# A change to a kernel

A Trainium2 kernel in raw Bass. Each change is traced through the code before it is run; then its result is given, and at the end why.

## The inputs

From the reference program:

~~~python
D_MODEL = 1024
BATCH = 1
SEQ = 128
DEPTH = 2
DEC_BATCH = 1
DEC_SEQ = 256
PAST_LEN = 128
GRID_W = 64
GROUP_W = D_MODEL // 4
HEAD_DIM = 64
MIX_W = 4 * GROUP_W
CONV_W = GROUP_W
MLA_HEADS = GROUP_W // HEAD_DIM
MLA_NOPE = HEAD_DIM
MLA_ROPE = HEAD_DIM // 2
MLA_V = HEAD_DIM
Q_LORA = D_MODEL // 4
KV_LORA = D_MODEL // 8
RET_HEADS = GROUP_W // HEAD_DIM
RET_DK = HEAD_DIM
RET_DV = HEAD_DIM
RET_CHUNK = 64
POOL_WINDOWS = (2, 4, 8, 16)
POOL_GROUPS = 4
POOL_CH = GROUP_W // POOL_GROUPS
PEER_HEADS = 8
PEER_N_KEYS = 128
PEER_EXPERTS = PEER_N_KEYS * PEER_N_KEYS
PEER_TOPK = 16
PEER_QDIM = 128
PEER_HALF = PEER_QDIM // 2
ROPE_BASE = 10000.0
AXIS_PAIRS = MLA_ROPE // 4
Q_BLOCK = 128
TOKEN_BLOCK = 128
EPS = 1e-6
OFF_MLA = 3 * CONV_W
OFF_RET = OFF_MLA + Q_LORA + KV_LORA + MLA_ROPE
OFF_POOL = OFF_RET + 4 * GROUP_W
IN_COLS = OFF_POOL + GROUP_W
kernel_name = 'hybrid_diffusion_prefix_step'
~~~

The reference program's inputs, by name, type and shape:

~~~text
x_prompt: float32 [1, 128, 1024]
x_sample: float32 [1, 256, 1024]
cache_mla_ckv: float32 [1, 2, 128, 128]
cache_mla_krope: float32 [1, 2, 128, 32]
state_ret: float32 [1, 2, 2, 4, 64, 64]
c: float32 [1, 1024]
c_ctx: float32 [1024]
w_mod: float32 [2, 1024, 6144]
b_mod: float32 [2, 6144]
norm1: float32 [2, 1024]
norm2: float32 [2, 1024]
w_in: float32 [2, 1024, 2464]
conv_w: float32 [2, 3, 256]
mla_q_norm: float32 [2, 256]
mla_w_uq: float32 [2, 256, 4, 96]
mla_kv_norm: float32 [2, 128]
mla_w_uk: float32 [2, 128, 4, 64]
mla_w_uv: float32 [2, 128, 4, 64]
ret_decay_logit: float32 [2, 2, 4]
pool_w: float32 [2, 4, 64, 64]
pool_scale: float32 [2, 256]
w_out: float32 [2, 1024, 1024]
peer_w_q: float32 [2, 1024, 1024]
peer_subkeys: float32 [2, 8, 2, 128, 64]
peer_u: float32 [2, 16384, 1024]
peer_v: float32 [2, 16384, 1024]
norm_f: float32 [1024]
~~~

## The kernel

This version passes the check below. Parts that the changes do not touch are left out, as marked.

~~~python
from contextlib import ExitStack
import numpy as np
import concourse.bass as bass
from concourse import mybir
F32 = mybir.dt.float32
U32 = mybir.dt.uint32
ALU = mybir.AluOpType
ACT = mybir.ActivationFunctionType
AX = mybir.AxisListType.X
P = 128
D = 1024
DC = D // P
DEPTH = 2
SEQ = 128
DEC = 256
PAST = 128
GROUP_W = D // 4
HD = 64
HEADS = GROUP_W // HD
ROPE = HD // 2
QK = HD + ROPE
Q_LORA = D // 4
KV_LORA = D // 8
GRID_W = 64
WINDOWS = (2, 4, 8, 16)
EPS = 1e-6
SM_SCALE = float(QK) ** -0.5
K_SCALE = float(HD) ** -0.5
OFF_MLA = 3 * GROUP_W
OFF_RET = OFF_MLA + Q_LORA + KV_LORA + ROPE
OFF_POOL = OFF_RET + 4 * GROUP_W
LAT = Q_LORA + KV_LORA + ROPE
PEER_H = 8
N_KEYS = 128
EXPERTS = N_KEYS * N_KEYS
TOPK = 16
PICKS = PEER_H * TOPK
LOWEST = -3.0e38
G = 4
U_SLOTS = G + 4
V_SLOTS = G + 3
NG = PICKS // G
DIAGS = 4
TAIL = 2
SEARCH_AHEAD = 4
IN_FIRST = 1
IN_SECOND, IN_THIRD = 5, 6
HEAD_MODS = [(0, 10), (0, 11), (1, 0)]
FIRST_BLOCKS = 5
ROW_US, ADD_US, DOTS_US = 2.1, 1.3, 5.4
HANDOVER_US = 0.5
PACE_US = 9.6
TILES = [[0], [1, 2], [3], [4, 5]]
STREAM = [0, 1, 0, 1]
LAYER = [0, 0, 1, 1]
M_OF = [0, 1, 1, 2, 3, 3]
XBUF = [0, 1, 2, 0, 1, 2]
H2BUF = [0, 0, 1, 0, 0, 1]
PROJ = [[0], [1, 2], [4, 3], [5]]
POS = [0, 0, 1, 1, 0, 1]
SH1, SC1, G1, SH2, SC2, G2 = range(6)
SEARCHED = [[(0, 2), (2, 4), (4, 8)]] + [[(0, 4), (4, 8)]] * 5
SCORED = [[(0, 1), (2, 3)]] + [[(0, 1, 2, 3)]] * 5
QUERY_PARTS = {0: [("qw", 0), ("qt", 0), ("qw", 1), ("qt", 1)], 2: [("qw", 0), ("qw", 1), ("qt", 0), ("qt", 1)]}
def nk_of(m):
    return 1 if STREAM[m] == 0 else 3
def projection(m):
    ts = PROJ[m]
    got = [("zm", t) for t in ts] + [("wide", m, "conv", t) for t in ts]
    for old, new in (("conv", "mixed"), ("mixed", "qk")):
        for t in ts:
            got += [("turn", m, old, t), ("wide", m, new, t)]
    for t in ts:
        got += [("turn", m, "qk", t), ("rvg", t)]
    return got
PARTS = ["conv", "mixed", "qk"]
TURNED = {"conv": 4, "mixed": 2, "qk": 4}
def staged(m, part, t):
    return (PARTS.index(part) * len(PROJ[m]) + PROJ[m].index(t)) % 4
def beats(stage):
# ... lines 81 to 83 left out
    if kind in ("logs", "rms"):
        return [(1, [])]
    if kind == "modrow":
        return [(7, [("modrow", *a)])]
    if kind == "modcol":
        return [(1, [("modcol", *a)])]
    if kind == "modscale":
        return [(1, [])]
# ... lines 92 to 95 left out
    if kind == "ln":
        got = [(4, []), (3, [("xnT", *a, b) for b in range(2)])]
        return got + ([(3, [("h2tok", a[1], b) for b in range(2)])] if a[0] == 2 else [])
    if kind == "score":
        return [(4 / len(half), [("s", a[0], b) for b in half]) for half in SCORED[a[0]]]
    if kind == "topk":
        h0, h1 = SEARCHED[a[0]][a[1]]
        got = [(3.3, [])] * 5 + [(1.6, [])] + [(2.4, [])] * 5 + [(1.7, [])] + [(1.5, [])] * 6 + [(1.6, [])]
        return [(w * (h1 - h0 + 1) / 5, banks) for w, banks in got]
    if kind == "gatey":
        return [(2, [("gate", 2, a[0], b) for b in range(2)])]
    if kind == "finish":
        return [(4, [])] + ([(4, [])] if a[0] >= 3 else [])
    m = a[0]
# ... lines 110 to 112 left out
    if kind == "mla":
        got = [(3, [])] * nt
        got += [(2, ([("ctxT", m)] if STREAM[m] and t == ts[0] else []) + [("latT", t)]) for t in ts]
        for t in ts:
            got += [(3, [("q", t)]), (2, [("qT", t)])]
# ... lines 118 to 125 left out
        got = [(1, [("inn", m, 0, i) for i in range(nt)])]
# ... lines 127 to 142 left out
    got = [(w, 0.0) for w, _ in beats(stage)]
# ... lines 144 to 153 left out
        got[0] = (0.0, 2.4)
    elif kind == "finish":
        got = [(0.0, 4.2)] + [(0.0, 3.5)] * (n - 1)
    elif kind == "out":
        got = [got[0]] + [(w, 1.4) for w, _ in got[1:]]
# ... lines 159 to 179 left out
        got = [(p + HANDOVER_US, v + HANDOVER_US) for p, v in got]
    return got
def shares(pe, dve):
    return min((max(PACE_US, pe + ROW_US * (G - n), dve + DOTS_US + ADD_US * n), n) for n in range(G))
# ... lines 184 to 202 left out
def announced(stage):
# ... lines 204 to 222 left out
    elif kind == "ln":
        if a != [1, 1] and a != [1, 2]:
            yield ("sumsq", ("ln", *a))
            yield ("std", ("ln", *a))
        yield ("xn", tuple(a))
        yield ("hT", tuple(a))
        if a[0] == 2:
            yield from (("h2", (a[1], b)) for b in range(2))
# ... lines 231 to 275 left out
    elif kind == "q":
        if len(TILES[a[0]]) == 1:
            yield from (("query_row", (a[0], b)) for b in range(2))
        yield from (("qp", (a[0], h)) for h in range(PEER_H))
    elif kind == "score":
        yield from (("scores", (a[0], b)) for b in range(4))
    elif kind == "topk":
        yield from [("gate_arg", tuple(a)), ("gate_exp", tuple(a)), ("picked", tuple(a))]
    elif kind == "finish":
        yield ("y_taken", a[0])
        yield ("updated", a[0])
        if a[0] >= 3:
            yield ("sumsq", ("final", a[0]))
            yield ("std", ("final", a[0]))
            yield ("final", a[0])
def mod_stages(l, js):
    return [(kind, l, j) for j in js for kind in ("modrow", "modcol")]
def woven(names, stages):
    left = {key: [(stage, i) for i in range(len(beats(stage)))] for key, stage in stages.items()}
    return [left[name].pop(0) for name in names.split()]
def mixers(m):
    one = "mla ret mla ret mla ret mla ret mla ret ret mla ret conv mla mla ret mla pool ret mla pool"
    two = "mla ret mla ret mla mla ret mla ret mla mla ret mla mla mla mla conv mla ret mla pool mla ret mla ret mla pool mla ret mla"
    return woven(one if len(TILES[m]) == 1 else two, {"mla": ("mla", m), "conv": ("conv", m), "ret": ("ret", m), "pool": ("pool", m)})
def queries(m):
    ts = TILES[m]
    if len(ts) == 1:
        got = woven("out out out ln ln", {"out": ("out", m), "ln": ("ln", 2, ts[0])})
    else:
        got = woven("out out out out first out first second second", {"out": ("out", m), "first": ("ln", 2, ts[0]), "second": ("ln", 2, ts[1])})
    return got + [(("q", m), i) for i in range(len(beats(("q", m))))]
def head_end():
    def one(kind, *a):
        return [((kind, *a[:-1]), a[-1])]
    picking = [(("topk", 0, 0), i) for i in range(len(beats(("topk", 0, 0))))]
    got = one('out', 0, 0) + one('out', 0, 1) + one('out', 0, 2) + one('modrow', 0, 10, 0) + one('ln', 2, 0, 0) + one('modrow', 0, 11, 0)
    got += one('ln', 2, 0, 1) + one('modcol', 0, 10, 0) + one('modcol', 0, 11, 0) + one('ln', 1, 2, 0) + one('q', 0, 0) + one('q', 0, 1)
    got += one('score', 0, 0) + one('ln', 1, 2, 1) + one('modrow', 1, 0, 0) + one('q', 0, 2) + one('q', 0, 3) + picking[0:13] + one('score', 0, 1)
    got += one('ln', 2, 0, 2) + one('ln', 1, 1, 0) + one('ln', 1, 1, 1) + picking[13:19] + one('modcol', 1, 0, 0)
    return got
def rows_of(m):
    return [(("ln", 2, t), 2) for t in TILES[m]]
def search(m, t, halves):
    got = [(("score", t), 0)]
    for g in range(halves):
        got += [(("topk", t, g), i) for i in range(len(beats(("topk", t, g))))]
    return got[:4] + rows_of(m) + got[4:]
def beside_search(m, t, g):
    project = [(("in", m), i) for i in range(len(beats(("in", m))))]
    picking = [(("topk", t, g), i) for i in range(len(beats(("topk", t, g))))]
    got, n = [], len(project)
    for k, beat in enumerate(project):
        got += [beat] + picking[len(picking) * k // n:len(picking) * (k + 1) // n]
    return got
def choose(t):
    return [("score", t), ("topk", t, 0), ("topk", t, 1)]
def needs(beat):
    stage, i = beat
    kind, *a = stage
    before = [(stage, i - 1)]
    if kind == "ln":
        which, t = a
        m = M_OF[t]
        if i == 0 and which == 2 and False:
            return [(("out", m), len(TILES[m]) + 1 + TILES[m].index(t))]
        return before
    if kind in ("ret", "pool", "finish"):
        return before
    if kind == "modcol" and False:
        return [(("modrow", *a), 0)]
    if kind == "out" and i == 1:
        return [((name, *a), len(beats((name, *a))) - 1) for name in ("mla", "ret", "pool", "conv")]
    if kind == "q":
        if len(TILES[a[0]]) == 1 and i >= 2:
            return [(stage, i - 2)]
        return [(("ln", 2, t), 1) for t in TILES[a[0]]] if i == 0 else []
    if kind == "score":
        return [(("q", M_OF[a[0]]), len(beats(("q", M_OF[a[0]]))) - 1)]
    if kind == "topk" and i == 0:
        return [(("score", a[0]), len(beats(("score", a[0]))) - 1)]
    if kind == "in":
        key = projection(a[0])[i]
# ... lines 358 to 364 left out
    got = []
    if nt <= i < 2 * nt:
        got = [i - nt]
    elif 2 * nt <= i < 4 * nt:
        got = [i - 1] if i % 2 else [(i - 2 * nt) // 2 + nt, i - 1]
    elif i < 4 * nt + 2 and i >= 4 * nt:
        got = list(range(nt, 2 * nt))
    elif i >= 4 * nt + 2:
        got = [i - 1] + ([4 * nt, 4 * nt + 1] if (i - 4 * nt - 2) % 4 == 0 else [])
    return [(stage, j) for j in got]
def schedule():
    def beats_of(stages):
        return [(w, (stage, i)) for stage in stages for i, (w, _) in enumerate(beats(stage))]
    def side_by_side(stages, others):
        main, side = [(beats(stage)[i][0], (stage, i)) for stage, i in stages], beats_of(others)
        total, n, at, got = sum(w for w, _ in main), len(side), 0, []
        for w, beat in main:
            got.append(beat)
            at += w
            while side and n - len(side) < n * at / total:
                got.append(side.pop(0)[1])
        return got + [beat for _, beat in side]
    def plain(stages):
        return [beat for _, beat in beats_of(stages)]
    def along(t, work):
        work = [(loads(stage)[i], (stage, i)) for stage, i in work]
        def deal(level):
            gaps, left = [[] for _ in range(NG)], list(work)
            for i in range(1, NG - TAIL):
                pe = dve = 0.0
                while left:
                    (p, v), beat = left[0]
                    if gaps[i] and shares(pe + p, dve + v)[0] > level:
                        break
                    if any(other in needs(beat) for other in gaps[i]):
                        break
                    pe, dve = pe + p, dve + v
                    gaps[i].append(left.pop(0)[1])
            return None if left else gaps
        level = shares(0.0, 0.0)[0]
        while deal(level) is None:
            level += 0.1
        got = []
        for i, gap in enumerate(deal(level)):
            got += gap + [("groups", t, i, i + 1)]
        return got
    ln_0 = [beat for _, beat in beats_of([("ln", 1, 0)])]
    order = [beat for _, beat in beats_of([("start", 0)] + mod_stages(0, range(2)))] + ln_0[:1]
    order += [beat for _, beat in beats_of(mod_stages(0, range(2, 4)) + [("modscale", 0, 1)])] + ln_0[1:]
    project_0 = [beat for _, beat in beats_of([("in", 0)])]
    side = [(("mla", 0), 0)] + plain([("logs",), ("decay", 0), ("rms", 1), ("rms", 2), ("keys", 0)])
    order += project_0[:IN_FIRST]
    for k, beat in enumerate(project_0[IN_FIRST:]):
        n = len(project_0) - IN_FIRST
        order += [beat] + side[len(side) * k // n:len(side) * (k + 1) // n]
    order += side_by_side(mixers(0)[1:], mod_stages(0, range(4, 10)) + [("modscale", 0, 2)])
    order += head_end()
    project = [beat for _, beat in beats_of([("in", 1)])]
    order += plain([("topk", 0, 1)])[:SEARCH_AHEAD]
    late, rest = [], project
    for g, n in (1, IN_SECOND), (2, IN_THIRD):
        picking = plain([("topk", 0, g)])
        if g == 1:
            picking = picking[SEARCH_AHEAD:]
        for k in range(n):
            late += [rest.pop(0)] + picking[len(picking) * k // n:len(picking) * (k + 1) // n]
    late += rest
    order += along(0, late + mixers(1) + queries(1) + search(1, 1, 1) + plain([("gatey", 0)]))
    order += along(1, plain([("finish", 0)] + choose(1)[2:] + choose(2) + mod_stages(1, range(1, 12))
                            + [("modscale", 1, 1), ("modscale", 1, 2), ("keys", 1), ("decay", 1), ("gatey", 1)]))
    order += along(2, plain([("finish", 1), ("ln", 1, 4), ("ln", 1, 3), ("in", 2)]) + mixers(2) + queries(2) + search(2, 3, 1)
                   + plain([("gatey", 2)]))
    order += along(3, plain([("finish", 2), ("ln", 1, 5)]) + beside_search(3, 3, 1) + mixers(3) + queries(3) + search(3, 4, 1) + plain([("gatey", 3)]))
    order += along(4, plain([("finish", 3)] + choose(4)[2:] + choose(5) + [("gatey", 4)]))
    order += along(5, plain([("finish", 4), ("gatey", 5)]))
    order += [beat for _, beat in beats_of([("finish", 5)])]
    return order
def vector_share():
    share, pe, dve = {}, 0.0, 0.0
    for what, i, *more in schedule():
        if what == "groups":
            if more[0]:
                share[i, more[0] - 1] = shares(pe, dve)[1]
            if more[1] == NG:
                share[i, more[0]] = 1
            pe = dve = 0.0
        else:
            pe, dve = pe + loads(what)[i][0], dve + loads(what)[i][1]
    return share
VECTOR_SHARE = vector_share()
def on_vector(n):
    return n % G >= G - VECTOR_SHARE[n // PICKS, n % PICKS // G]
VECTOR_ROWS = [0]
for _n in range(len(M_OF) * PICKS):
    VECTOR_ROWS.append(VECTOR_ROWS[-1] + on_vector(_n))
def vector_rows(n):
    return VECTOR_ROWS[n + 1]
def tensor_rows(n):
    return n + 1 - VECTOR_ROWS[n + 1]
def plan():
    ring, taken = 6, 2
    order = schedule()
    bank, place, blocks, value, total = {}, {}, [], {}, {}
    uses, at, size = [0] * ring, 0, ring
    for what, i, *_ in order:
        if what == "groups":
            if size == ring:
# ... lines 472 to 483 left out
    blocks.sort(key=lambda b: place[b[3]])
    return ring, taken, uses, order, bank, blocks, value
def hybrid_step(nc, a, c, outs):
    y_prompt, y_sample, new_ckv, new_krope, new_state = outs
    RING, TAKEN, USES, ORDER, BANK, BLOCKS, VALUE = plan()
    WSLOTS, QUARTERS = 6, 4
    HEAD_SLOTS = WSLOTS + U_SLOTS + V_SLOTS - 1
    LAST_OF_QUARTER = (1, 3, 5)
# ... lines 492 to 503 left out
    with ExitStack() as ctx:
        def sb(name, shape, dt=F32):
            return ctx.enter_context(nc.sbuf_tensor(name, shape, dt))
        def sem(name):
            return ctx.enter_context(nc.semaphore(name))
# ... lines 509 to 514 left out
        VC = 68
# ... lines 516 to 533 left out
        hT = sb("hT", [P, DC, DEC])
# ... lines 535 to 545 left out
        def part(n):
            at[0] += n
            return scratch[:, at[0] - n:at[0]]
# ... lines 549 to 588 left out
        vbuf = sb("vbuf", [P, V_SLOTS, D])
# ... lines 590 to 593 left out
        acc = sb("acc", [P, D])
        logit = acc[:, 0:48].rearrange("p (n k) -> p n k", n=3)
        psum = [ctx.enter_context(nc.psum_tensor(f"bank{i}", [P, 512], F32)) for i in range(RING - TAKEN)]
        h2_bank = ctx.enter_context(nc.psum_tensor("h2_bank", [P, TAKEN, 512], F32))
        psum += [h2_bank[:, i, :] for i in range(TAKEN)]
        ysum = ctx.enter_context(nc.psum_tensor("ysum", [P, 2, 512], F32))
# ... lines 600 to 677 left out
        diag_built = sem("diag_built")
        kr_dram = a["cache_mla_krope"]
        u_rows = a["peer_u"].rearrange("l e d -> (l e) d")
        v_rows = a["peer_v"].rearrange("l e d -> (l e) d")
        def slot(*key):
            return BANK[key][0]
        def use(*key):
            return BANK[key][1] + 1
        def nth(name, key):
            return VALUE[name, key]
        def beat_of(i, stage, running, body, *args):
            if i == 0:
                running[stage] = body(*args)
            if running[stage] is None:
                assert len(beats(stage)) == 1, stage
            else:
                assert next(running[stage], "over") is None, stage
                if i == len(beats(stage)) - 1:
                    assert next(running[stage], "over") == "over", stage
        def early(which, t):
            return which == 1 and t in (1, 2)
        def tok(m, t):
            return TILES[m].index(t), slice(P * POS[t], P * POS[t] + P)
        def mrow(l, j):
            home = vbuf[:, 0, :] if l == 0 or (l, j) in HEAD_MODS else hT[:, 0:4, :].rearrange("p f n -> p (f n)")
            return home[:, 512 * (j % 2):512 * (j % 2) + 512]
        def quarter_home(q):
            at = slot_of[q]
            if at < WSLOTS:
                return wring[:, at, :, :]
            row = ubuf[:, at - WSLOTS, :] if at < WSLOTS + U_SLOTS else vbuf[:, at - WSLOTS - U_SLOTS + 1, :]
            return row.rearrange("p (k n) -> p k n", n=512)
        def span(tiles):
            return slice(P * POS[tiles[0]], P * POS[tiles[0]] + P * len(tiles))
        SMALL = []
        SMALL.append((iota16[:, :], c["iota16"].partition_broadcast(P)))
        SMALL.append((pos3[:, :, :], c["pos3"]))
        SMALL.append((cs[:, :, :, :], c["rope"]))
        SMALL.append((band[:, :, :, :], c["band"]))
        SMALL.append((edge[:, :, :, :], c["edge"]))
        SMALL.append((logit[:, 0, :], a["ret_decay_logit"].rearrange("l r h -> (l r h)").partition_broadcast(P)))
        N_SMALL = len(SMALL)
        def layer_loads(l):
            loads = [(rel[:, :, :], c["rel"]),
                     (w_uq[:, :, :], a["mla_w_uq"][l].rearrange("(k p) h d -> p k (h d)", p=P)),
                     (w_ukv[:, 0, :], a["mla_w_uk"][l].rearrange("r h d -> r (h d)")),
                     (w_ukv[:, 1, :], a["mla_w_uv"][l].rearrange("r h d -> r (h d)")),
                     (ctx_ckv[:, :], a["cache_mla_ckv"][0, l]), (ctx_kr[:, :], kr_dram[0, l])]
            for g in range(2):
                half = slice(HD * g, HD * g + HD)
                loads.append((w_pool[half, :, :], a["pool_w"][l, g:4:2].rearrange("q i o -> i q o")))
                for r in range(2):
                    loads.append((s0[half, :, HD * r:HD * r + HD], a["state_ret"][0, l, r, g:4:2].rearrange("q k v -> k q v")))
            return loads
        N_LAYER = len(layer_loads(0))
        def kv_norm(l):
            return a["mla_kv_norm"][l].partition_broadcast(P)
        keys_home = cand[:, 0:1024].rearrange("n (h d) -> n h d", h=2 * PEER_H)
        def keys_rows(l):
            return a["peer_subkeys"][l].rearrange("h q n d -> n (h q) d")
        ROWS = [(0, 8, a["c_ctx"].rearrange("(k p) -> k p", p=P)), (8, 8, a["c"][0].rearrange("(k p) -> k p", p=P)),
# ... lines 739 to 743 left out
        NORM = {1: 16, 2: 32}
        QNORM, CONVW, POOLS, BMOD = 48, 52, 64, VC
        block = ctx.enter_context(nc.Block())
        @block.sync
        def _(sp):
# ... lines 749 to 751 left out
            def weight(n):
                what, layer, cc, last = BLOCKS[n]
                rows = a[what][layer].rearrange("(k p) n -> p k n", p=P)
                for j in range(QUARTERS):
                    q = QUARTERS * n + j
                    if held_by[q] is not None:
                        m, k = divmod(held_by[q], QUARTERS)
                        if k < QUARTERS - 1:
# ... lines 760 to 774 left out
            def layer_constants(l):
                for dst, src in layer_loads(l):
                    sp.dma_start(dst, src).then_inc(layer_landed[l], 16)
                sp.dma_start(kvn[:, :], kv_norm(l)).then_inc(kvn_landed[l], 16)
                sp.dma_start(keys_home, keys_rows(l)).then_inc(keys_landed[l], 16)
            n = FIRST_BLOCKS
            for stage, i, *_ in ORDER:
                if stage == "groups" or i:
                    continue
                if stage == ("keys", 1):
                    sp.wait_ge(picked_ready, nth("picked", (2, 1)))
                    sp.wait_ge(mixed_ready, nth("mixed", TILES[1][-1]))
                    layer_constants(1)
                if stage == ("finish", 3):
                    sp.wait_ge(y_conv_ready, nth("y_conv", 3))
                    sp.dma_start(normf, a["norm_f"].partition_broadcast(P)).then_inc(normf_landed, 16)
# ... lines 791 to 795 left out
        def _(pe):
            def block(what, layer, last):
                return block_at[what, layer, last]
            def quarter(n, k, cols):
                return quarter_home(QUARTERS * n + k // 2)[:, k % 2, cols]
            def landed(n, k):
                q = QUARTERS * n + k // 2
                return w_landed[slot_of[q]], landed_at[q]
            def start(_):
                pe.wait_ge(rows_landed, 16 * (len(ROWS) + 1))
                pe.wait_ge(ident_landed, 16)
                pe.wait_ge(bank_free[slot("vec")], use("vec"))
                ps = psum[slot("vec")]
                pe.transpose(ps[:, 0:VC], vec_rows[0:VC, 0, :], ident[0:VC, 0:VC])
                pe.transpose(ps[:, VC:VC + 96], vec_rows[0:96, 1, :], ident[0:96, 0:96]).then_inc(bank_filled[slot("vec")], 1)
                pe.wait_ge(cond_ready, nth("cond", 0))
            def modrow(l, j):
                key = ("modrow", l, j)
                n = block("w_mod", l, key)
                pe.wait_ge(bank_free[slot(*key)], use(*key))
                ps = psum[slot(*key)]
                for k in range(DC):
                    g = 32 * (k % 4)
                    if k % 2 == 0:
                        pe.wait_ge(*landed(n, k))
                    mm = pe.matmul(ps[g:g + 32, :], cond[:, 2 * k:2 * k + 32], quarter(n, k, slice(0, 512)), start=(k < 4), stop=(k >= 4))
                    if k in LAST_OF_QUARTER:
                        mm.then_inc(w_used, 1)
                mm.then_inc(bank_filled[slot(*key)], 1)
            def modcol(l, j):
                key = ("modcol", l, j)
                pe.wait_ge(pair_sum_ready, 1)
                pe.wait_ge(mrow_ready, nth("mrow", (l, j)))
                pe.wait_ge(bank_free[slot(*key)], use(*key))
                ps = psum[slot(*key)]
                for i in range(4):
                    mm = pe.matmul(ps[:, 2 * i:2 * i + 2], mrow(l, j)[:, P * i:P * i + P], pair_sum[:, :], start=True, stop=True)
                mm.then_inc(bank_filled[slot(*key)], 1)
            def keys(l):
                pe.wait_ge(small_landed, 16 * N_SMALL)
                pe.wait_ge(layer_landed[l], 16 * N_LAYER)
                pe.wait_ge(keys_landed[l], 16)
                for b in range(2):
                    pe.wait_ge(bank_free[slot("sk", l, b)], use("sk", l, b))
                    ps = psum[slot("sk", l, b)]
                    for i in range(4):
                        h = 4 * b + i
                        mm = pe.transpose(ps[:, P * i:P * i + P], cand[:, P * h:P * h + P], ident[:, :])
                    mm.then_inc(bank_filled[slot("sk", l, b)], 1)
            def ln(which, t):
# ... lines 846 to 856 left out
                if which == 2:
                    pe.wait_ge(hT_ready, nth("hT", (which, t)))
                    for b in range(2):
                        key = ("h2tok", t, b)
# ... lines 861 to 866 left out
            def project(m):
                l = LAYER[m]
                last = PROJ[m][-1]
                def tokens(key, t, n, width):
                    pe.wait_ge(bank_free[slot(*key)], use(*key))
                    ps = psum[slot(*key)]
                    for k in range(DC):
                        if k % 2 == 0 and t == PROJ[m][0]:
                            pe.wait_ge(*landed(n, k))
                        mm = pe.matmul(ps[:, 0:width], hT[:, k, span([t])], quarter(n, k, slice(0, width)), start=(k == 0), stop=(k == DC - 1))
                        if k in LAST_OF_QUARTER and t == last:
                            mm.then_inc(w_used, 1)
                    mm.then_inc(bank_filled[slot(*key)], 1)
                for t in PROJ[m]:
                    pe.wait_ge(hT_ready, nth("hT", (1, t)))
                for key in projection(m):
                    kind, t = key[0], key[-1]
# ... lines 884 to 980 left out
            def ret(m):
                l, s, nt = LAYER[m], STREAM[m], len(TILES[m])
                T = P * nt
                pe.wait_ge(rqk_ready, nth("rqk", m))
                def inner(h):
                    q, g = h // 2, HD * (h % 2)
                    for i in range(nt):
                        pe.wait_ge(bank_free[slot("inn", m, h, i)], use("inn", m, h, i))
                        ps = psum[slot("inn", m, h, i)]
                        pe.matmul(ps[:, 0:T], rqk[g:g + HD, 2 + q, span([TILES[m][i]])],
                                                          rqk[g:g + HD, q, span(TILES[m])], start=True, stop=True).then_inc(bank_filled[slot("inn", m, h, i)], 1)
# ... lines 992 to 1033 left out
            def pool_(m):
                l, s, nt = LAYER[m], STREAM[m], len(TILES[m])
                T = P * nt
# ... lines 1037 to 1062 left out
            def gate(which, n, l, s):
                pe.wait_ge(bank_free[slot("modcol", l, 5 if which == 1 else 11)], use("modcol", l, 5 if which == 1 else 11) + 1)
                for b in range(2):
                    pe.wait_ge(bank_free[slot("gate", which, n, b)], use("gate", which, n, b))
                    ps = psum[slot("gate", which, n, b)]
                    kind = G1 if which == 1 else G2
                    for k in range(4):
                        col = modc[:, l, 8 * kind + 4 * b + k, s:s + 1]
                        mm = pe.matmul(ps[:, P * k:P * k + P], col.to_broadcast([P, P]), ident[:, :], start=True, stop=True)
                    mm.then_inc(bank_filled[slot("gate", which, n, b)], 1)
# ... lines 1073 to 1093 left out
            def query(m):
                T = P * len(TILES[m])
                for t in TILES[m]:
                    pe.wait_ge(hT_ready, nth("hT", (2, t)))
                if len(TILES[m]) == 1:
                    for kind, b in QUERY_PARTS[m]:
# ... lines 1100 to 1117 left out
                for b in range(2):
                    n = block("peer_w_q", LAYER[m], ("qp", m, 4 * b + 3))
                    for i in range(4):
# ... lines 1121 to 1123 left out
                        for k in range(DC):
                            if k % 2 == 0 and i == 0:
                                pe.wait_ge(*landed(n, k))
                            mm = pe.matmul(ps[:, 0:T], quarter(n, k, slice(P * i, P * i + P)), hT[:, k, span(TILES[m])], start=(k == 0), stop=(k == DC - 1))
                            if k in LAST_OF_QUARTER and i == 3:
                                mm.then_inc(w_used, 1)
                        mm.then_inc(bank_filled[slot(*key)], 1)
                        yield
            def score(t):
                m = M_OF[t]
                _, cc = tok(m, t)
# ... lines 1135 to 1145 left out
            def gatey(t):
                gate(2, t, LAYER[M_OF[t]], STREAM[M_OF[t]])
                yield
            def groups(t, lo, hi):
                def group(i, first, last):
                    rows = [r for r in range(G) if not on_vector(PICKS * t + G * i + r)]
                    for r in rows:
                        pick = PICKS * t + G * i + r
                        n = tensor_rows(pick)
                        pe.wait_ge(v_landed[pick % V_SLOTS], 16 * (pick // V_SLOTS + 1))
                        pe.wait_ge(diag_built, n)
                        for b in range(2):
                            mm = pe.matmul(ysum[:, b, :], diag[:, (n - 1) % DIAGS, :], vbuf[:, pick % V_SLOTS, 512 * b:512 * b + 512],
                                           start=first and r == rows[0], stop=last and r == rows[-1], skip_group_check=True)
                        mm.then_inc(v_free, 1)
                if lo <= 1 < hi:
# ... lines 1162 to 1169 left out
            for stage, i, *more in ORDER:
# ... lines 1171 to 1174 left out
                if kind == "start":
                    beat_of(i, stage, running, start, *n)
                elif kind == "modrow":
                    beat_of(i, stage, running, modrow, *n)
                elif kind == "modcol":
                    beat_of(i, stage, running, modcol, *n)
                elif kind == "keys":
                    beat_of(i, stage, running, keys, *n)
# ... lines 1183 to 1194 left out
                elif kind == "q":
                    beat_of(i, stage, running, query, *n)
                elif kind == "score":
                    beat_of(i, stage, running, score, *n)
                elif kind == "gatey":
                    beat_of(i, stage, running, gatey, *n)
        @block.scalar
        def _(act):
            def std(key, *parts):
                act.wait_ge(sumsq_ready, nth("sumsq", key))
                for dst, src, n in parts:
                    ins = act.activation(dst, src, ACT.Sqrt, scale=1.0 / n, bias=EPS)
                ins.then_inc(std_ready, 1)
            def start(_):
                act.wait_ge(bank_filled[slot("vec")], use("vec"))
                act.activation(cols[:, :], psum[slot("vec")][:, 0:VC + 96], ACT.Copy)\
                   .then_inc(bank_free[slot("vec")], 1)
                act.wait_ge(bank_free[slot("vec")], use("vec") + 1)
                act.wait_ge(cond_padded, 1)
                act.activation(cond[:, 0:2 * DC].rearrange("p (k s) -> p s k", s=2), cols[:, 0:16].rearrange("p (s k) -> p s k", s=2), ACT.Silu)\
                   .then_inc(cond_ready, 1)
                act.wait_ge(cond_ready, nth("cond", 0))
            def logs():
                act.wait_ge(abs_logit_ready, nth("abs_logit", 0))
                act.activation(logit[:, 1, :], logit[:, 1, :], ACT.Exp, scale=-1.0).then_inc(act_done, 1)
                act.wait_ge(act_done, 1)
                act.activation(logit[:, 2, :], logit[:, 1, :], ACT.Ln, bias=1.0).then_inc(log1p_ready, 1)
            def modrow(l, j):
                n = 12 * l + j
                if n >= 2:
                    key = ("modcol", (n - 2) // 12, (n - 2) % 12)
                    act.wait_ge(bank_filled[slot(*key)], use(*key))
                act.wait_ge(bank_filled[slot("modrow", l, j)], use("modrow", l, j))
                act.activation(mrow(l, j), psum[slot("modrow", l, j)][:, :], ACT.Copy)\
                   .then_inc(bank_free[slot("modrow", l, j)], 1)
                act.wait_ge(bank_free[slot("modrow", l, j)], use("modrow", l, j) + 1)
                act.sem_inc(mrow_ready, 1)
            def keys(l):
                for b in range(2):
                    act.wait_ge(bank_filled[slot("sk", l, b)], use("sk", l, b))
                    act.activation(skT[:, 4 * b:4 * b + 4, :].rearrange("p h n -> p (h n)"), psum[slot("sk", l, b)][:, 0:512], ACT.Copy)\
                       .then_inc(bank_free[slot("sk", l, b)], 1)
                    act.wait_ge(bank_free[slot("sk", l, b)], use("sk", l, b) + 1)
                act.sem_inc(sk_ready, 1)
            def decay_(l):
                for h in range(HEADS):
                    act.wait_ge(decay_arg_ready, nth("decay_arg", (l, h)))
                    act.activation(decay[:, h, :], decay[:, h, :], ACT.Exp).then_inc(decay_exp_ready, 1)
                for r in range(2):
                    for h in range(HEADS):
                        k = 8 * l + 4 * r + h
                        act.activation(dcol[:, r, h, :], pos3[:, r, :], ACT.Exp, scale=log_decay[:, k:k + 1]).then_inc(decay_col_ready, 1)
            def rms(t):
                std(("ln", 1, t), (stat[:, 47 + t:48 + t], stat[:, 2:3], D))
            def ln(which, t):
# ... lines 1250 to 1260 left out
                for b in range(2):
# ... lines 1262 to 1264 left out
                    for k in range(4):
                        f = 4 * b + k
                        ins = act.activation(hT[:, f, cc], ps[:, P * k:P * k + P], ACT.Identity,
                                             scale=moda[:, l, which - 1, s, f:f + 1],
                                             bias=modc[:, l, 8 * (SH1 if which == 1 else SH2) + f, s:s + 1])
# ... lines 1270 to 1282 left out
            def project(m):
# ... lines 1284 to 1286 left out
                for key in projection(m):
# ... lines 1288 to 1294 left out
                    elif kind == "wide":
                        part = key[2]
                        n = P * TURNED[part]
                        if part == "mixed":
                            act.activation(zp[:, i, :], ps[:, n:512], ACT.Copy)
                        if part == "qk" and STREAM[M_OF[t]] == 0:
                            act.activation(rk[:, :], ps[:, GROUP_W:512], ACT.Copy)
                        act.activation(by_token[:, staged(m, part, t), 0:n], ps[:, 0:n], ACT.Copy).then_inc(bank_free[slot(*key)], 1)
# ... lines 1303 to 1306 left out
                    elif kind == "turn":
# ... lines 1308 to 1311 left out
                        act.wait_ge(bank_free[slot(*key)], use(*key) + 1)
                        if part == "mixed" and t == PROJ[m][-1]:
                            act.sem_inc(za_ready, 1)
                        if part == "qk" and t == PROJ[m][-1]:
                            act.sem_inc(rqk_ready, 1)
                    else:
# ... lines 1318 to 1429 left out
            def pool_(m):
                T = P * len(TILES[m])
# ... lines 1432 to 1446 left out
            def out(m):
                for b in range(2):
                    act.wait_ge(bank_filled[slot("gate", 1, m, b)], use("gate", 1, m, b))
                    act.activation(gate_row[:, 512 * b:512 * b + 512], psum[slot("gate", 1, m, b)][:, 0:512], ACT.Copy)\
                       .then_inc(bank_free[slot("gate", 1, m, b)], 1)
                    act.wait_ge(bank_free[slot("gate", 1, m, b)], use("gate", 1, m, b) + 1)
                    act.sem_inc(gate_ready, 1)
                yield
                for t in TILES[m]:
                    yield
                    yield
            def query(m):
                T = P * len(TILES[m])
# ... lines 1460 to 1476 left out
                for h in range(PEER_H):
# ... lines 1478 to 1482 left out
                    yield
            def score(t):
                if t:
                    act.wait_ge(picked_ready, nth("picked", (t - 1, len(SEARCHED[t - 1]) - 1)))
# ... lines 1487 to 1496 left out
            def topk(t, g):
                for _ in range(12):
                    yield
                act.wait_ge(gate_arg_ready, nth("gate_arg", (t, g)))
                h0, h1 = SEARCHED[t][g]
                act.activation(cv[:, h0:h1, :], cv[:, h0:h1, :], ACT.Exp).then_inc(gate_exp_ready, 1)
                for _ in range(7):
                    yield
            def finish(t):
                yield
                if t >= 3:
                    std(("final", t), (stat[:, 1:2], stat[:, 0:1], D))
                    act.wait_ge(final_ready, nth("final", t))
                    dst = y_prompt[0] if t == 3 else y_sample[0, P * (t - 4):P * (t - 4) + P, :]
                    act.dma_start(dst, xn[:, :]).then_inc(y_stored, 16)
                    yield
            def groups(t, lo, hi):
                def group(i):
                    act.wait_ge(u_free, PICKS * t + G * i + G)
                    act.activation(act_dot[:, :], dot[:, :], ACT.Gelu_apprx_tanh).then_inc(gelu_done, 1)
                    for r in range(G):
                        if r == 0:
                            act.wait_ge(coef_done, i + (NG * t + 1))
                        if on_vector(PICKS * t + G * i + r):
                            continue
                        n = tensor_rows(PICKS * t + G * i + r)
                        if n > DIAGS:
                            act.wait_ge(v_free, n - DIAGS)
                        act.activation(diag[:, (n - 1) % DIAGS, :], ident[:, :], ACT.Copy, scale=coef[:, i % 2, r:r + 1]).then_inc(diag_built, 1)
# ... lines 1526 to 1577 left out
        def _(dve):
            steps = [0]
            def counted():
                steps[0] += 1
                return 1
            def rstd(dst, key):
                dve.sem_inc(sumsq_ready, 1)
                dve.wait_ge(std_ready, nth("std", key))
                dve.reciprocal(dst, dst).then_inc(dve_done, counted())
                dve.wait_ge(dve_done, steps[0])
            def start(_):
                for b in range(RING):
                    dve.sem_inc(bank_free[b], 1)
                dve.memset(cond[:, :], 0.0).then_inc(cond_padded, 1)
                dve.wait_ge(ident_landed, 16)
                dve.tensor_reduce(pair_sum[:, :], ident[:, :].rearrange("p (g r) -> p r g", g=4)[:, 0:2, :], AX, ALU.add).then_inc(pair_sum_ready, 1)
                dve.wait_ge(cond_ready, nth("cond", 0))
            def logs():
                dve.wait_ge(small_landed, 16 * N_SMALL)
                dve.scalar_tensor_tensor(out=logit[:, 1, :], in0=logit[:, 0, :], scalar=-1.0, in1=logit[:, 0, :],
                                             op0=ALU.mult, op1=ALU.max).then_inc(abs_logit_ready, 1)
                dve.wait_ge(abs_logit_ready, nth("abs_logit", 0))
                dve.wait_ge(log1p_ready, nth("log1p", 0))
                dve.tensor_scalar(log_decay[:, :], logit[:, 0, :], 0.0, None, ALU.min).then_inc(dve_done, counted())
                dve.wait_ge(dve_done, steps[0])
                dve.tensor_tensor(log_decay[:, :], log_decay[:, :], logit[:, 2, :], ALU.subtract).then_inc(decay_log_ready, 1)
                dve.wait_ge(decay_log_ready, nth("decay_log", 0))
            def modcol(l, j):
                key = ("modcol", l, j)
                dve.wait_ge(bank_filled[slot(*key)], use(*key))
                ps = psum[slot(*key)]
                bias = cols[:, BMOD + 48 * l + 4 * j:BMOD + 48 * l + 4 * j + 4]
                dve.tensor_tensor(modc[:, l, 4 * j:4 * j + 4, :], ps[:, 0:8].rearrange("p (k s) -> p k s", s=2),
                                  bias.unsqueeze(2).to_broadcast([P, 4, 2]), ALU.add).then_inc(bank_free[slot(*key)], 1)
                dve.wait_ge(bank_free[slot(*key)], use(*key) + 1)
            def modscale(l, which):
                kind = SC1 if which == 1 else SC2
                for s in range(2):
                    ins = dve.scalar_tensor_tensor(out=moda[:, l, which - 1, s, :], in0=modc[:, l, 8 * kind:8 * kind + 8, s],
                                                   scalar=1.0, in1=cols[:, NORM[which] + 8 * l:NORM[which] + 8 * l + 8],
                                                   op0=ALU.add, op1=ALU.mult)
                ins.then_inc(mods_ready, 1)
                dve.wait_ge(mods_ready, nth("mods", (l, which)))
# ... lines 1621 to 1637 left out
            def rms(t):
                dve.wait_ge(x_landed[t], 16)
                xt = x[:, XBUF[t], :]
                dve.tensor_tensor_reduce(h2[:, 1, :], xt, xt, 1.0, 0.0, ALU.mult, ALU.add, stat[:, 2:3]).then_inc(dve_done, counted())
                dve.wait_ge(dve_done, steps[0])
                rstd(stat[:, 47 + t:48 + t], ("ln", 1, t))
                dve.sem_inc(rms_ready, 1)
# ... lines 1645 to 1662 left out
            def project(m):
                for _ in projection(m):
                    yield
            def rope(dst, src, i, heads, tmp):
                def table(k):
                    return cs[:, i, k, :].unsqueeze(1).to_broadcast([P, heads, ROPE])
# ... lines 1669 to 1741 left out
            def conv(m):
                T = P * len(TILES[m])
# ... lines 1744 to 1747 left out
                for f in range(2):
                    def w(tap):
                        k = CONVW + 6 * l + 2 * tap + f
                        return cols[:, k:k + 1]
                    dve.tensor_tensor(u, za[:, 2 + f, span(TILES[m])], za[:, 4 + f, span(TILES[m])], ALU.mult).then_inc(dve_done, counted())
                    dve.wait_ge(dve_done, steps[0])
                    dve.tensor_scalar(acc, u, w(1), None, ALU.mult).then_inc(dve_done, counted())
                    dve.wait_ge(dve_done, steps[0])
                    dve.scalar_tensor_tensor(out=acc[:, 1:T], in0=u[:, 0:T - 1], scalar=w(0), in1=acc[:, 1:T],
# ... lines 1757 to 1768 left out
            def ret(m):
                l, s, nt = LAYER[m], STREAM[m], len(TILES[m])
                T = P * nt
# ... lines 1772 to 1825 left out
                    def per_head(v):
                        return v.unsqueeze(2).to_broadcast([P, HEADS, HD])
# ... lines 1828 to 1864 left out
                def each(op):
                    for k in range(len(src)):
                        op(k).then_inc(dve_done, counted())
                    dve.wait_ge(dve_done, steps[0])
# ... lines 1869 to 1878 left out
            def topk(t, g):
# ... lines 1880 to 1885 left out
                yield from best16([tv[:, k, :] for k in ks], [ti[:, k, :] for k in ks], [s_sb[:, N_KEYS * k:N_KEYS * k + N_KEYS] for k in ks])
                def by_head(tile, order):
                    rows = tile[:, PEER_H * half:PEER_H * half + PEER_H, :].rearrange(order, q=2)
                    return rows[:, four] if order.endswith("h q k") else rows[:, :, four]
# ... lines 1890 to 1936 left out
                yield
            def finish(t):
                dve.wait_ge(v_free, tensor_rows(PICKS * t + PICKS - 1))
                halves = [slice(512 * b, 512 * b + 512) for b in range(2)]
                for b in range(2):
                    dve.tensor_tensor(acc[:, halves[b]], ysum[:, b, :], acc[:, halves[b]], ALU.add).then_inc(dve_done, counted())
                dve.wait_ge(dve_done, steps[0])
                dve.sem_inc(y_taken, 1)
                for b in range(2):
                    key = ("gate", 2, t, b)
                    dve.wait_ge(bank_filled[slot(*key)], use(*key))
                    dve.tensor_tensor(acc[:, halves[b]], acc[:, halves[b]], psum[slot(*key)][:, 0:512], ALU.mult).then_inc(bank_free[slot(*key)], 1)
                for b in range(2):
                    key = ("gate", 2, t, b)
# ... lines 1951 to 1972 left out
            def groups(t, lo, hi):
                def add_rows(i):
                    for r in range(G):
                        n = PICKS * t + G * i + r
                        if not on_vector(n):
                            continue
                        dve.wait_ge(v_landed[n % V_SLOTS], 16 * (n // V_SLOTS + 1))
                        if vector_rows(n) - 1 == (vector_rows(PICKS * t - 1) if t else 0):
                            dve.tensor_scalar(acc[:, :], vbuf[:, n % V_SLOTS, :], coef[:, i % 2, r:r + 1], None, ALU.mult).then_inc(v_added, 1)
                        else:
                            dve.wait_ge(v_added, vector_rows(n) - 1)
                            dve.scalar_tensor_tensor(out=acc[:, :], in0=vbuf[:, n % V_SLOTS, :], scalar=coef[:, i % 2, r:r + 1], in1=acc[:, :],
                                                     op0=ALU.mult, op1=ALU.add).then_inc(v_added, 1)
                def group(i):
                    for r in range(G):
                        n = PICKS * t + G * i + r
                        dve.wait_ge(u_landed[n % U_SLOTS], 16 * (n // U_SLOTS + 1))
                        dve.tensor_tensor_reduce(ubuf[:, n % U_SLOTS, :], ubuf[:, n % U_SLOTS, :], h2_bank[:, :, :].rearrange("p b n -> p (b n)"), 1.0, 0.0, ALU.mult, ALU.add,
                                                 dot[:, r:r + 1]).then_inc(u_free, 1)
                    if i:
                        add_rows(i - 1)
                    dve.wait_ge(gelu_done, NG * t + i + 1)
                    dve.tensor_tensor(coef[:, i % 2, :], act_dot[:, :], gates[:, t % 2, G * i:G * i + G], ALU.mult).then_inc(coef_done, 1)
                    dve.wait_ge(coef_done, NG * t + i + 1)
# ... lines 1997 to 2039 left out
            def fetch(rows, buf, landed, slots, n):
                t, p = n // PICKS, n % PICKS
                pool.indirect_dma_start(buf[:, n % slots, :], None, rows, bass.IndirectOffsetOnAxis(eidx[:, t % 2, p:p + 1], 0))\
                    .then_inc(landed[n % slots], 16)
            def fetch_u(n):
                if n >= U_SLOTS:
                    pool.wait_ge(u_free, n - U_SLOTS + 1)
                fetch(u_rows, ubuf, u_landed, U_SLOTS, n)
            def fetch_v(n):
                held = n - V_SLOTS
                if n == 0:
                    key = ("modcol", *HEAD_MODS[-1])
                    pool.wait_ge(bank_filled[slot(*key)], use(*key))
                if held >= 0 and on_vector(held):
                    pool.wait_ge(v_added, vector_rows(held))
                elif held >= 0:
                    pool.wait_ge(v_free, tensor_rows(held))
                fetch(v_rows, vbuf, v_landed, V_SLOTS, n)
# ... lines 2058 to 2096 left out
    def window(L):
        out = np.zeros((L, 4, L), f)
        q = np.arange(L)
        for g, w in enumerate(WINDOWS):
            lo, hi = np.clip(q - w // 2, 0, L), np.clip(q + w // 2, 0, L)
            k = np.arange(L)[:, None]
            out[:, g, :] = ((k >= lo) & (k < hi)) / (hi - lo).astype(f) - (k == q)
        return out
# ... lines 2105 to 2109 left out
_OUTS = [((1, SEQ, D), "float32"), ((1, DEC, D), "float32"), ((1, DEPTH, SEQ, KV_LORA), "float32"),
         ((1, DEPTH, SEQ, ROPE), "float32"), ((1, DEPTH, 2, HEADS, HD, HD), "float32")]
_INS = ["x_prompt", "x_sample", "cache_mla_ckv", "cache_mla_krope", "state_ret", "c", "c_ctx", "w_mod", "b_mod", "norm1",
        "norm2", "w_in", "conv_w", "mla_q_norm", "mla_w_uq", "mla_kv_norm", "mla_w_uk", "mla_w_uv", "ret_decay_logit",
        "pool_w", "pool_scale", "w_out", "peer_w_q", "peer_subkeys", "peer_u", "peer_v", "norm_f"]
def kernel(**inputs):
# ... lines 2116 to 2119 left out
    def declare(prefix, named):
        aps = {}
        for name, v in named.items():
            v = np.ascontiguousarray(v)
            arrays[f"{prefix}_{name}_dram"] = v
            aps[name] = nc.dram_tensor(f"{prefix}_{name}_dram", v.shape, mybir.dt.from_np(v.dtype), kind="ExternalInput").ap()
        return aps
    ins = declare("in", {name: inputs[name] for name in _INS})
    consts = declare("shape", shape_constants())
    outs = [nc.dram_tensor(f"out_{i}_dram", shape, mybir.dt.from_np(np.dtype(dt)), kind="ExternalOutput").ap()
# ... lines 2130 to 2134 left out
~~~

## The check

Each version is built for the chip and then run in the instruction-level simulator with its race detector on. The run must end, and the outputs must be finite and agree with the reference within bounds. A version can fail by a data race, a semaphore race, a deadlock, NaN or inf, wrong values, a read of memory that it has not written, or a refusal by the build. The simulator fills memory that was never written with NaN and refuses most reads of bytes that still belong to an earlier tile. The race detector takes semaphore waits and drains, with what follows from them, as order. Queue order serves between TensorE's matmuls and transposes, except in the row-tile case below; on another engine it does not order a compute instruction's write after an earlier compute instruction's read, whatever the distance. It also counts as data races, when nothing orders them, two engines on one PSUM bank and 32-partition quadrant, reads included; two matmuls from different row tiles of one tiling mode into one bank and quadrant; and two Pool instructions in which different Q7 cores both read or both write the same 16 partitions, the cores being counted from each operand's start partition. A wait on an engine's compute instruction covers its earlier compute instructions. Most reads of SBUF or PSUM bytes last written under another tensor's name are refused, padding included.

## Change 1, to the kernel above

~~~diff
--- before.py
+++ after.py
@@ -45,7 +45,7 @@
 SEARCH_AHEAD = 4
 IN_FIRST = 1
 IN_SECOND, IN_THIRD = 5, 6
-HEAD_MODS = [(0, 10), (0, 11), (1, 0)]
+HEAD_MODS = [(0, 10), (0, 11), (1, 0), (1, 1), (1, 2), (1, 3)]
 FIRST_BLOCKS = 5
 ROW_US, ADD_US, DOTS_US = 2.1, 1.3, 5.4
 HANDOVER_US = 0.5
@@ -310,8 +310,9 @@
     picking = [(("topk", 0, 0), i) for i in range(len(beats(("topk", 0, 0))))]
     got = one('out', 0, 0) + one('out', 0, 1) + one('out', 0, 2) + one('modrow', 0, 10, 0) + one('ln', 2, 0, 0) + one('modrow', 0, 11, 0)
     got += one('ln', 2, 0, 1) + one('modcol', 0, 10, 0) + one('modcol', 0, 11, 0) + one('ln', 1, 2, 0) + one('q', 0, 0) + one('q', 0, 1)
-    got += one('score', 0, 0) + one('ln', 1, 2, 1) + one('modrow', 1, 0, 0) + one('q', 0, 2) + one('q', 0, 3) + picking[0:13] + one('score', 0, 1)
-    got += one('ln', 2, 0, 2) + one('ln', 1, 1, 0) + one('ln', 1, 1, 1) + picking[13:19] + one('modcol', 1, 0, 0)
+    got += one('score', 0, 0) + one('ln', 1, 2, 1) + one('modrow', 1, 0, 0) + one('modrow', 1, 1, 0) + one('modrow', 1, 2, 0)
+    got += one('modrow', 1, 3, 0) + one('q', 0, 2) + one('q', 0, 3) + picking[0:13] + one('score', 0, 1) + one('ln', 2, 0, 2) + one('ln', 1, 1, 0)
+    got += one('ln', 1, 1, 1) + picking[13:19] + one('modcol', 1, 0, 0) + one('modcol', 1, 1, 0) + one('modcol', 1, 2, 0) + one('modcol', 1, 3, 0)
     return got
 def rows_of(m):
     return [(("ln", 2, t), 2) for t in TILES[m]]
@@ -430,7 +431,7 @@
             late += [rest.pop(0)] + picking[len(picking) * k // n:len(picking) * (k + 1) // n]
     late += rest
     order += along(0, late + mixers(1) + queries(1) + search(1, 1, 1) + plain([("gatey", 0)]))
-    order += along(1, plain([("finish", 0)] + choose(1)[2:] + choose(2) + mod_stages(1, range(1, 12))
+    order += along(1, plain([("finish", 0)] + choose(1)[2:] + choose(2) + mod_stages(1, range(4, 12))
                             + [("modscale", 1, 1), ("modscale", 1, 2), ("keys", 1), ("decay", 1), ("gatey", 1)]))
     order += along(2, plain([("finish", 1), ("ln", 1, 4), ("ln", 1, 3), ("in", 2)]) + mixers(2) + queries(2) + search(2, 3, 1)
                    + plain([("gatey", 2)]))
@@ -699,7 +700,10 @@
         def tok(m, t):
             return TILES[m].index(t), slice(P * POS[t], P * POS[t] + P)
         def mrow(l, j):
-            home = vbuf[:, 0, :] if l == 0 or (l, j) in HEAD_MODS else hT[:, 0:4, :].rearrange("p f n -> p (f n)")
+            if (l, j) not in HEAD_MODS:
+                home = vbuf[:, 0, :] if l == 0 else hT[:, 0:4, :].rearrange("p f n -> p (f n)")
+            else:
+                home = acc[:, :] if l and j >= 2 else vbuf[:, 0, :]
             return home[:, 512 * (j % 2):512 * (j % 2) + 512]
         def quarter_home(q):
             at = slot_of[q]
@@ -1221,7 +1225,7 @@
                 act.activation(logit[:, 2, :], logit[:, 1, :], ACT.Ln, bias=1.0).then_inc(log1p_ready, 1)
             def modrow(l, j):
                 n = 12 * l + j
-                if n >= 2:
+                if n >= 2 and not (l and j >= 2 and (l, j) in HEAD_MODS):
                     key = ("modcol", (n - 2) // 12, (n - 2) % 12)
                     act.wait_ge(bank_filled[slot(*key)], use(*key))
                 act.wait_ge(bank_filled[slot("modrow", l, j)], use("modrow", l, j))
~~~

### Trace

1. The hunks, in order.
 - `HEAD_MODS` gains (1,1), (1,2), (1,3). This feeds `mrow` and the key in `fetch_v`.
 - `head_end` adds three `modrow` beats after `('modrow', 1, 0, 0)` and three `modcol` beats after `('modcol', 1, 0, 0)`. Touched: w_mod blocks, six ring banks, `mrow_ready`.
 - `along(1, ...)` starts its `mod_stages` at 4 instead of 1.
 - `mrow` puts (1,2) and (1,3) in `acc`, (1,0) and (1,1) in `vbuf[:, 0, :]`, and (1,4) onward in `hT` as before.
 - The Scalar `modrow` drops its wait on the earlier `modcol` for (1,2) and (1,3).

2. Is every stage still emitted once? The head has modrow and modcol for (1,0) to (1,3), and `range(4, 12)` gives the other eight. `modscale` (1,1) still comes after all of layer 1's columns. `mrow_ready` rises once per Scalar `modrow`, in the order 0, 1, 2, 3, 4..., and no modcol precedes its own modrow. The values come from `nth`, derived from the order (`announced` is partly left out). The count is consistent.

3. Addresses by `mrow`:
 - (0,10): vbuf 0, columns 0:512. (0,11): vbuf 0, 512:1024.
 - (1,0): vbuf 0, 0:512. (1,1): vbuf 0, 512:1024.
 - (1,2): acc 0:512. (1,3): acc 512:1024.
 - (1,4): hT half 0. (1,5): hT half 1.
 `acc` is `[P, D]` F32 with D = 1024, so both halves fit. The copy is [128, 512] from PSUM to SBUF, legal for ScalarE, and the PE reads [128, 128] slices from SBUF. No allocation grows.

4. Can (1,1) overwrite (0,11) in vbuf before that is read? n = 13, the new condition is true because j = 1, and the key is ("modcol", 0, 11). Scalar waits on `bank_filled` of that modcol, whose increment sits on its last matmul. The head places modcol (0,11) before `q 0 0`, well ahead of modrow (1,1), so the wait can be met. For (1,0), n = 12 waits on modcol (0,10) likewise.

5. For (1,2), n = 14, the old wait would be on modcol (1,0), which now stands at the end of the head, after `modrow 1 2`. Kept, that would have been a cycle, with PE waiting behind a Scalar engine that waits for PE. The condition `not (l and j >= 2 and (l, j) in HEAD_MODS)` removes it for n = 14 and 15. For (1,4), n = 16, it is not in `HEAD_MODS`, so the wait on modcol (1,2) stands, and that has been issued in the head.

6. With that wait gone, what orders Scalar's write of acc 0:512 after earlier users of those bytes? `logit` is `acc[:, 0:48]`. Its accesses: the `SMALL` DMA; Vector's abs; Scalar's `Exp` and `Ln`; Vector's `ALU.min` read of logit 0 and subtract of logit 2.
 - Vector's last read carries `decay_log_ready`, on which Vector itself waits inside `logs`.
 - `("decay", 0)` follows in `side`, and Scalar's `decay_` waits `decay_arg_ready` for (0, h), which is announced after Vector has passed `logs`.
 - Apart from that, Vector's modcol (0,4) to (0,11) come after `logs`. Scalar's modrow (1,1) precedes (1,2) and waits on PE's modcol (0,11).
 The Vector part of `decay_` is left out, but its argument is produced after Vector's `wait_ge(decay_log_ready, ...)` in program order, and that semaphore covers the logit reads. The reuse of logit is ordered. It is a view of the same tensor, so the name rule is met too.

7. Does another stage use the outer `acc` between modrow (1,2) and modcol (1,3)? Apart from the mod stages themselves, the stages in between are q, topk, score, ln(2,0) and ln(1,1). Parts of these bodies are left out. In the schedule, q, score, topk and ln also run in the gaps of `along`, while `groups` keeps a running sum in `acc` through `add_rows`. A scratch use there would destroy that sum, so these stages cannot hold data in it. In `conv`, `acc` has width T and is passed to `tensor_scalar` without slicing, evidently a local view, and `conv` is not in this window.

8. Next writer of `acc`: `add_rows` for tile 0, `dve.tensor_scalar(acc[:, :], ...)`. It must come after PE's reads in modcol (1,2) and (1,3). Vector's `modcol` starts with `dve.wait_ge(bank_filled[slot(*key)], use(*key))`, met by the last of the four matmuls. Vector runs modcol (1,2) and (1,3) in the head, before any `("groups", 0, ...)`, so the sum's first write follows both reads. That first row overwrites with `ALU.mult` and reads no old acc, so leftover mod values do not enter y.

9. RAW on acc: Scalar writes, waits its own `bank_free` count, then does `act.sem_inc(mrow_ready, 1)`. PE waits `nth("mrow", (l, j))`. The data is complete before it is read. All 128 partitions are written: the four `g` strips of PSUM are each covered at all 512 columns. The matmuls with different `g` go to column tiles, K being 128 in each.

10. vbuf slot 0: `fetch_v(0)` waits on `("modcol", *HEAD_MODS[-1])`, now (1,3), the last in PE order, so it covers PE's reads of (1,0) and (1,1). PE cannot be held up by Pool there, since the head needs no V row. No cycle.

11. hT: previously (1,1) was the first to write hT columns inside along(1); now (1,4) is. Scalar writes after `bank_filled` of modrow (1,4), a PE instruction behind PE's earlier reads of hT in query(1). That position is later than before, not earlier. (1,5), n = 17, waits on modcol (1,3), and half 1 of hT has no earlier mod row. (1,6) waits on (1,4). Good.

12. Banks: three more modrow uses and three more modcol uses shift the ring. Each modrow bank is freed by Scalar's copy, each modcol bank by Vector's add, both with one increment. PE's modrow (1,1) to (1,3) need only earlier frees. Vector is in `ln` or `topk` then, and none of those waits on the new modrows. The four modcols at the end are freed in turn by Vector. Could one land on the two `h2_bank` banks? Before `groups` the ring has size 6 and `plan` shrinks at the first group; the guard on that handover is left out, though `USES` is returned for such counts. H2 also has SBUF buffers (`h2[:, 1, :]`, `H2BUF`). No printed line shows a clash.

13. Weights: the three w_mod blocks move into the head and take `HEAD_SLOTS` places by `plan` and lines left out. On PE they stand before `q 0 2`, whose blocks already used those places, so the last head block on PE is still that of `q 0 2`. `VECTOR_SHARE` is recomputed from the order.

14. Weighing: the riskiest new access is Scalar's unguarded copy into `acc`. Behind it is the log/decay chain, and ahead of it Vector's modcol wait on `bank_filled`. Both close. What remains is unseen ring and weight placement, derived from the order. The forecast is that the version passes.

Verdict before the run: it passes the check (chance of passing: 80 in 100).

### Result

The version passed the check. It also gave the right result on a Trainium2 chip.

## Why change 1 passed

A near version failed with a data race:

~~~text
RaceCondition: Single-core race (core 0)
WRITE(vbuf) without proper synchronization with prior op READ(vbuf) which is PE instruction #357, but this WRITE is only synchronized with PE instructions through #352.
Prior Instruction I-1177 :  PE Matmult wait:S[w_landed14]>=80 out=[dt.float32@bank0_set:[[512, 32], [1, 512]]] in=[dt.float32@vbuf_set+1024:[[7168, 128], [1, 512]], dt.float32@cond_set+8:[[46, 128], [1, 32]]] start_tensor_calc=False stop_tensor_calc=True tile_size=(128, 32) tile_position=(0, 0) 
[cut]
~~~

From that version to this one:

~~~diff
--- before.py
+++ after.py
@@ -701,5 +701,8 @@
             return TILES[m].index(t), slice(P * POS[t], P * POS[t] + P)
         def mrow(l, j):
-            home = vbuf[:, j // 2 if l else 0, :] if l == 0 or (l, j) in HEAD_MODS else hT[:, 0:4, :].rearrange("p f n -> p (f n)")
+            if (l, j) not in HEAD_MODS:
+                home = vbuf[:, 0, :] if l == 0 else hT[:, 0:4, :].rearrange("p f n -> p (f n)")
+            else:
+                home = acc[:, :] if l and j >= 2 else vbuf[:, 0, :]
             return home[:, 512 * (j % 2):512 * (j % 2) + 512]
         def quarter_home(q):
~~~

The riskiest place is where the mod rows (1,2) and (1,3) are put, since the Scalar engine writes them without the `modcol` wait that the change removes. `home = acc[:, :] if l and j >= 2 else vbuf[:, 0, :]` puts them in `acc`, which holds no weights.

In the near version `vbuf[:, j // 2 if l else 0, :]` gave j = 2 and 3 row 1 of `vbuf`. By `quarter_home`, `vbuf[:, at - WSLOTS - U_SLOTS + 1, :]`, rows from 1 up are homes of weight quarters: with WSLOTS 6 and U_SLOTS 8, slot 14 is row 1. The message shows exactly that: a PE matmul waiting on `w_landed14` reads `vbuf_set+1024` with `cond` as the other operand, so it is a `modrow` matmul reading its weights. A later write of `vbuf`, likely the Scalar copy into `mrow`, was ordered only through PE #352, not #357. Row 0 is never a weight home.

In `acc`, the earlier use is `logit`, whose last Vector read raises `decay_log_ready`, on which Vector waits before going on. The later use is `add_rows`; Vector first waits on `bank_filled` in `modcol` (1,2) and (1,3), which the last matmul of each raises. The rule that an unordered write after a read is a race comes from the check and the message.

The trace in hindsight. The forecast was right. Steps 6 and 8 decided it: `acc` is free of `logit` before, and read out before `add_rows` after. Step 11 holds: in `along(1)` the first write of `hT` was the row (1,1) and is now (1,4), in the other half of that home, and in the new version half 1 of `hT` has no mod row before (1,5). Step 7 rested on bodies left out, and its inference is a guess; steps 12 and 13 rested on `plan`. Step 13 never asked whether a mod row lands on a weight home, the near version's fault. The pass settles the doubts on banks and weight placement for this build.

To carry over. When a copy's wait is dropped and its destination moved into a shared buffer, list every other tenant of those bytes, weight slots computed by a helper included, and name the wait that orders the last reader before the copy and the copy's reader before the next writer.
